# A change to a kernel

A Trainium2 kernel in Tile for eight cores. Each change is traced through the code before it is run; then its result is given, and at the end why.

## The inputs

From the reference program:

~~~python
D_MODEL = 1024
BATCH = 1
SEQ = 2048
DEPTH = 1
D_MIX = D_MODEL
D_GLA = D_MIX // 2
D_CONV = D_MIX - D_GLA
GLA_HEADS = 4
GLA_DV = D_GLA // GLA_HEADS
GLA_DK = GLA_DV // 2
GLA_DQK = GLA_HEADS * GLA_DK
GLA_LOWRANK = 16
GATE_NORMALIZER = 16.0
CHUNK = 64
CONF_KERNEL = 31
CONF_GROUPS = 4
FFN_HIDDEN = 2816
FFN_KERNEL = 3
N_MOD = 6
EPS = 1e-6
SPLITS = (GLA_DQK, 2 * GLA_DQK, 2 * GLA_DQK + D_GLA, 2 * GLA_DQK + 2 * D_GLA,
          2 * GLA_DQK + 2 * D_GLA + GLA_LOWRANK)
IN_COLS = 2 * GLA_DQK + 2 * D_GLA + GLA_LOWRANK + 2 * D_CONV
kernel_name = "hymba_gla_conformer_convffn_adaln"
_drawn_inputs = setup_float32
def setup_float32(seed: int = 0) -> dict:
    key = jax.random.key(0)
    ks = jax.random.split(key, 22)
    def nrm(k, shape, scale):
        return jax.random.normal(k, shape, jnp.float32) * scale
    F2 = 2 * FFN_HIDDEN
    return {
        "x": nrm(ks[0], (BATCH, SEQ, D_MODEL), 1.0),
        "c": nrm(ks[1], (BATCH, D_MODEL), 1.0),
        "ada_w": nrm(ks[2], (DEPTH, D_MODEL, N_MOD * D_MODEL), D_MODEL ** -0.5),
        "ada_b": nrm(ks[3], (DEPTH, N_MOD * D_MODEL), 0.02),
        "norm1_g": 1.0 + nrm(ks[4], (DEPTH, D_MODEL), 0.02),
        "w_in": nrm(ks[5], (DEPTH, D_MODEL, IN_COLS), D_MODEL ** -0.5),
        "w_alpha": nrm(ks[6], (DEPTH, GLA_LOWRANK, GLA_DQK), GLA_LOWRANK ** -0.5),
        "b_alpha": nrm(ks[7], (DEPTH, GLA_DQK), 0.1),
        "gla_norm_g": 1.0 + nrm(ks[8], (DEPTH, GLA_DV), 0.02),
        "conf_dw_w": nrm(ks[9], (DEPTH, CONF_KERNEL, D_CONV), CONF_KERNEL ** -0.5),
        "conf_dw_b": nrm(ks[10], (DEPTH, D_CONV), 0.02),
        "conf_gn_g": 1.0 + nrm(ks[11], (DEPTH, D_CONV), 0.02),
        "conf_gn_b": nrm(ks[12], (DEPTH, D_CONV), 0.02),
        "conf_pw_w": nrm(ks[13], (DEPTH, D_CONV, D_CONV), D_CONV ** -0.5),
        "conf_pw_b": nrm(ks[14], (DEPTH, D_CONV), 0.02),
        "w_out": nrm(ks[15], (DEPTH, D_MIX, D_MODEL), D_MIX ** -0.5),
        "norm2_g": 1.0 + nrm(ks[16], (DEPTH, D_MODEL), 0.02),
        "w_up": nrm(ks[17], (DEPTH, D_MODEL, F2), D_MODEL ** -0.5),
        "ffn_dw_w": nrm(ks[18], (DEPTH, FFN_KERNEL, F2), FFN_KERNEL ** -0.5),
        "ffn_dw_b": nrm(ks[19], (DEPTH, F2), 0.02),
        "w_down": nrm(ks[20], (DEPTH, FFN_HIDDEN, D_MODEL), FFN_HIDDEN ** -0.5),
        "final_g": 1.0 + nrm(ks[21], (D_MODEL,), 0.02),
    }
def setup_float32(seed=0):
    import zlib
    import numpy as np
    out = dict(_drawn_inputs(seed))
    spreads = {}
    factors = {'norm1_g': 3.88,
     'gla_norm_g': 7.395,
     'conf_dw_b': 27.143,
     'conf_gn_g': 64.0,
     'conf_gn_b': 64.0,
     'conf_pw_b': 57.264,
     'norm2_g': 13.232,
     'ffn_dw_b': 14.087,
     'final_g': 7.694}
    for name, (base, spread) in spreads.items():
        noise = np.random.default_rng([zlib.crc32(name.encode()), seed]).standard_normal(out[name].shape)
        drawn = base * np.exp(spread * noise) if base else spread * noise
        out[name] = __import__('jax').numpy.asarray(drawn.astype(out[name].dtype))
    for name, factor in factors.items():
        out[name] = (out[name] * factor).astype(out[name].dtype)
    return out
def setup_inputs():
    return {k: jnp.asarray(v).astype(jnp.bfloat16) for k, v in setup_float32(0).items()}
~~~

## The kernel

This version passes the check below. Parts that the changes do not touch are left out, as marked.

~~~python
import concourse.bass as bass
from concourse import mybir
from concourse.kernels.custom_comms.operand import get_peer_info
from concourse.libnrt import ArmIdentity
from concourse.masks import make_identity
BF = mybir.dt.bfloat16
F32 = mybir.dt.float32
AF = mybir.ActivationFunctionType
OP = mybir.AluOpType
P = 128
EPS = 1e-6
NT = 288
# ... lines 13 to 16 left out
def kernel(tc, ins, outs):
    nc = tc.nc
    out = outs[0]
    x = ins["x"][0]
    V, A, G, T, S = nc.vector, nc.scalar, nc.gpsimd, nc.tensor, nc.sync
# ... lines 22 to 25 left out
    with ExitStack() as es:
        wp = es.enter_context(tc.sbuf_pool(name="wp", bufs=1))
        lp = es.enter_context(tc.sbuf_pool(name="lp", bufs=1))
        ps = es.enter_context(tc.psum_pool(name="ps", bufs=6))
        mid = tc.sbuf_pool(name="mid", bufs=1)
        mp = mid.__enter__()
        es.enter_context(tc.manual_schedule(engines={ET.PE, ET.Activation, ET.SP, ET.DVE, ET.Pool}))
        def bank(name, shape=None, dtype=F32):
            return ps.tile(shape or [P, 512], dtype, tag="bank", name=name)
        def abank(name, shape=None, dtype=F32):
            return ps.tile(shape or [P, 512], dtype, tag="abank", bufs=2, name=name)
        ev1 = lp.tile([P, 8, 2], F32, name="ev1")
        ev2 = lp.tile([P, 8, 4], F32, name="ev2")
        ev3 = mp.tile([P, 8, 256], BF, name="ev3")
        ev0 = mp.tile([P, 8, 2], F32, name="ev0")
        ev4 = lp.tile([P, 8, 16], BF, name="ev4")
        kp_ = lambda v: v.rearrange("(k p) -> k p", p=P)
        R1 = lp.tile([20, P], BF, name="R1")
        w_in = ins["w_in"][0].rearrange("(k p) f -> p k f", p=P)
        ada = ins["ada_w"][0].rearrange("(k p) f -> p k f", p=P)
        ada1 = wp.tile([P, 8, 256], BF, tag="wup", bufs=6, name="ada1")
        xo = mp.tile([P, 2, 1024], BF, tag="a4", name="xo")
        xh = mp.tile([HALO, 1024], BF, name="xh")
        wal = lp.tile([P, 8, 32], BF, name="wal")
        walpha = lp.tile([P, 256], BF, name="walpha")
        G.memset(wal[:], 0.0)
        G.memset(walpha[:], 0.0)
        A.dma_start(out=R1[0:8, :], in_=kp_(ins["c"][0]))
        A.preload_act_table_set("silu_and_others")
        A.dma_start(out=R1[8:16, :], in_=kp_(ins["norm1_g"][0]))
        A.dma_start(out=R1[18:20, :], in_=kp_(ins["b_alpha"][0]))
        S.dma_start(out=xo[:, 0, :], in_=x[bass.ds(pid * 256, P), :])
        S.dma_start(out=ada1[:], in_=ada[:, :, bass.ds(pid * 256, 256)])
        S.dma_start(out=R1[16:18, :], in_=kp_(ins["ada_b"][0, bass.ds(pid * 256, 256)]))
        hrow = ((pid + 7) % 8) * 256 + 224
        S.dma_start(out=xh[:], in_=x[bass.ds(hrow, HALO), :])
# ... lines 62 to 67 stand in the diff
        for nm, n in (("norm2_g", 8), ("gla_norm_g", 1), ("conf_dw_b", 4), ("conf_gn_g", 4),
                      ("conf_gn_b", 4), ("conf_pw_b", 4), ("ffn_dw_b", 44)):
            small.append((R2[r0:r0 + n, :], kp_(ins[nm][0])))
            r0 += n
        fdw = ins["ffn_dw_w"][0].rearrange("t (k p) -> t k p", p=P)
        small.append((R2[69:113, :], fdw[2]))
        small.append((R2[113:121, :], kp_(ins["final_g"])))
        R3 = lp.tile([92, P], BF, name="R3")
        small.append((R3[88:92, :], kp_(ins["ada_b"][0, bass.ds(pid * 512 + 2048, 512)])))
        small.append((R3[0:88, :], fdw[0:2].rearrange("t k p -> (t k) p")))
        Q = lp.tile([P, 4, 32], BF, name="Q")
        cw = ins["conf_dw_w"][0]
        for m in range(8):
            n = 4 if m < 7 else 3
            small.insert(0, (Q[16 * m:16 * m + 16, 0:n, :], cw[4 * m:4 * m + n, :].rearrange("s (g c) -> g s c", c=32)))
        small.reverse()
        def smalls(n):
            for _ in range(min(n, len(small))):
                d, sr = small.pop()
                S.dma_start(out=d, in_=sr)
        sync = mybir.DependencyInfo(mybir.DependencyClass.Sync, mybir.DependencyReason.DATA)
        issued = []
        queue = []
        wu = []
        for j in range(2):
            t = wp.tile([P, 8, 2, 256], BF, tag=f"t{2 + j}", name=f"wu{j}")
            queue.append((t[:, :, 1, :], w_in[:, :, 2064 + 256 * j:2064 + 256 * j + 256]))
            queue.append((t[:, :, 0, :], w_in[:, :, 1552 + 256 * j:1552 + 256 * j + 256]))
            wu.append(t)
        wv = wp.tile([P, 8, 512], BF, tag="t1", name="wv")
        for j in range(2):
            queue.append((wv[:, :, 256 * j:256 * j + 256], w_in[:, :, 512 + 256 * j:768 + 256 * j]))
        ada2 = wp.tile([P, 8, 512], BF, tag="wup", bufs=6, name="ada2")
        for j in range(2):
            queue.append((ada2[:, :, 256 * j:256 * j + 256], ada[:, :, bass.ds(pid * 512 + 2048 + 256 * j, 256)]))
        wg = wp.tile([P, 8, 512], BF, tag="t4", name="wg")
        for j in range(2):
            queue.append((wg[:, :, 256 * j:256 * j + 256], w_in[:, :, 1024 + 256 * j:1280 + 256 * j]))
        wpw = wp.tile([P, 4, 512], BF, tag="t5", name="wpw")
        queue.append((wpw[:], ins["conf_pw_w"][0].rearrange("(k p) f -> p k f", p=P)))
        wo = wp.tile([P, 8, 1024], BF, tag="wo", name="wo")
        wosrc = ins["w_out"][0].rearrange("(k p) f -> p k f", p=P)
        for j in (2, 3, 0, 1):
            queue.append((wo[:, 2 * j:2 * j + 2, :], wosrc[:, 2 * j:2 * j + 2, :]))
        wusrc = ins["w_up"][0].rearrange("(k p) f -> p k f", p=P)
        wdsrc = ins["w_down"][0].rearrange("(k p) f -> p k f", p=P)
        wup, wd = [], []
        def need_up(j):
            t = wp.tile([P, 8, 2, 256], BF, tag="wup", bufs=6, name=f"wup{j}")
            queue.append((t[:, :, 0, :], wusrc[:, :, 256 * j:256 * j + 256]))
            queue.append((t[:, :, 1, :], wusrc[:, :, 2816 + 256 * j:2816 + 256 * j + 256]))
            wup.append(t)
        def need_down(j):
            n = 4 if j < 5 else 2
            t = wp.tile([P, n, 1024], BF, tag=f"t{j}", name=f"wd{j}")
            for hf in range(n // 2):
                queue.append((t[:, 2 * hf:2 * hf + 2, :], wdsrc[:, 4 * j + 2 * hf:4 * j + 2 * hf + 2, :]))
            wd.append(t)
        def bulk(n, after=None, ahead=3):
            for _ in range(n):
                dst, src = queue.pop(0)
                ld = S.dma_start(out=dst, in_=src)
                if after is not None:
                    tc.add_manual_dep(ld.ins, after.ins.name, sync, reason="order of loads")
                elif len(issued) >= ahead:
                    tc.add_manual_dep(ld.ins, issued[-ahead].ins.name, sync, reason="order of loads")
                issued.append(ld)
        ident = lp.tile([P, P], BF, name="ident")
        make_identity(nc, ident[:])
        G.memset(Q[:], 0.0)
        warm = lp.tile([P, 256], BF, name="warm")
        V.memset(warm[:], 0.0)
        onesf = lp.tile([P, 256], F32, name="onesf")
        nhalf = lp.tile([P, 3], F32, name="nhalf")
# ... lines 142 to 144 left out
        ones = lp.tile([P, P], BF, name="ones")
        V.memset(ones[:], 1.0 / 128.0)
        epsb = lp.tile([P, 1], F32, name="epsb")
        V.memset(epsb[:], EPS)
        tab = lp.tile([P, 32], F32, name="tab")
# ... lines 150 to 153 left out
        rmask = lp.tile([P, 8], F32, name="rmask")
        V.tensor_copy(rmask[:], tab[:, bass.ds(8 - vpid, 8)])
        onehot = lp.tile([P, 8], F32, name="onehot")
        V.tensor_copy(onehot[:], tab[:, bass.ds(24 - vpid, 8)])
        V.memset(onesf[:], 1.0)
        cent = lp.tile([P, P], BF, name="cent")
        V.tensor_scalar(cent[:], ident[:], -1.0 / 128.0, None, op0=OP.add)
        D4 = lp.tile([P, 32], BF, name="D4")
        for s in range(4):
            V.tensor_copy(D4[32 * s:32 * s + 32, :], ident[32 * s:32 * s + 32, 32 * s:32 * s + 32])
        with tc.collective(replica_groups=GROUPS, shared_outs=[ev0[:], ev1[:], ev2[:], ev3[:], ev4[:]], sems=5) as cc:
            def transpose_rows(R, n, name):
                pt = bank(name + "p", [P, 128], BF)
                T.transpose(pt[:, 0:n], R[0:n, :], ident[0:n, 0:n])
                return pt
            rp = bank("rp", [P, 128], BF)
            wb = bank("wb", [P, 264])
            def warmup(n):
                for _ in range(n):
                    T.matmul(wb[:, 0:256], lhsT=ident[:], rhs=warm[:], start=True, stop=True, skip_group_check=True)
            T.transpose(rp[:, 64:72], R1[0:8, :], ident[0:8, 0:8])
            warmup(8)
            cact = lp.tile([P, 8], BF, name="cact")
# ... lines 177 to 180 left out
            xT = lp.tile([P, 8, 256], BF, name="xT")
            def stat(t):
                n = P if t < 2 else HALO
                src = xo[:, t, :] if t < 2 else xh[:]
                A.activation(junk[0:n, :], src, AF.Square, accum_out=ss[0:n, t:t + 1])
            def scale(t):
                n = P if t < 2 else HALO
                c = slice(t, t + 1)
                V.tensor_scalar(rst[0:n, c], ss[0:n, c], 1.0 / 1024.0, EPS, op0=OP.mult, op1=OP.add)
                G.tensor_tensor(rst[0:n, c], rst[0:n, c], nhalf[0:n, c], op=OP.pow)
            def diag(t):
                n = P if t < 2 else HALO
                c = slice(t, t + 1)
                V.tensor_scalar(DH[0:n, t, 0:n], ident[0:n, 0:n], rst[0:n, c], None, op0=OP.mult)
            def raw(t):
                pt = abank("xtp", [P, 8, P], BF)
                for k in range(8):
                    T.transpose(pt[:, k, :], xo[:, t, k * P:(k + 1) * P], ident[:])
                return pt
            pt0 = raw(0)
            stat(0)
# ... lines 202 to 208 stand in the diff
                for k in range(8):
                    T.matmul(m1p[:, j:j + 1], lhsT=ada1[:, k, j * P:(j + 1) * P], rhs=cact[:, k:k + 1],
                             start=(k == 0), stop=(k == 7), skip_group_check=True)
            T.transpose(rp[:, 0:20], R1[0:20, :], ident[0:20, 0:20])
            c1 = lp.tile([P, 12], F32, name="c1")
            V.tensor_copy(c1[:], rp[:, 8:20])
            m1 = lp.tile([P, 2], F32, name="m1")
# ... lines 216 to 221 stand in the diff
            pt1 = raw(1)
            stat(1)
            scale(1)
# ... lines 225 to 231 stand in the diff
            for q in range(4):
                S.dma_start(out=walpha[32 * q:32 * q + 16, :], in_=ins["w_alpha"][0])
            for _ in range(6):
# ... lines 235 to 241 stand in the diff
                             rhs=DH[:, t, :], start=True, stop=True, skip_group_check=True)
                else:
                    T.matmul(xns[k][:, 0:HALO], lhsT=xh[:, k * P:(k + 1) * P], rhs=DH[0:HALO, 2, 0:HALO],
                             start=True, stop=True, skip_group_check=True)
            def fill(k, n):
# ... lines 247 to 263 stand in the diff
            nbal = lp.tile([P, 2], F32, name="nbal")
            V.tensor_scalar(nbal[:], c1[:, 10:12], -1.0, None, op0=OP.mult)
            hT = mp.tile([P, 8, NT], BF, tag="hT", name="hT")
            for k in range(8):
                if k % 2:
                    A.activation(hT[:, k, :], xns[k][:, 0:NT], AF.Identity, bias=ev1f[:, k:k + 1], scale=a1[:, k:k + 1])
                else:
                    V.tensor_scalar(hT[:, k, :], xns[k][:, 0:NT], a1[:, k:k + 1], ev1f[:, k:k + 1], op0=OP.mult, op1=OP.add)
            own = slice(HALO, NT)
            cmask = lp.tile([P, P], BF, name="cmask")
            G.memset(cmask[:], 1.0)
            G.affine_select(out=cmask[:], in_=cmask[:], compare_op=OP.is_ge, fill=0.0, base=0, pattern=[[1, P]],
                            channel_multiplier=-1)
            G.memset(cmask[0:64, 64:128], 0.0)
            def proj(pt_ap, w, cols, tok):
                for k in range(8):
                    T.matmul(pt_ap, lhsT=w[:, k, cols], rhs=hT[:, k, tok], start=(k == 0), stop=(k == 7))
            kp = abank("kp", [P, 2, 256])
            for k in range(8):
                for j in range(2):
                    T.matmul(kp[:, j, :], lhsT=wqk[:, k, 256 + j * P:384 + j * P], rhs=hT[:, k, own],
                             start=(k == 0 and j == 0), stop=(k == 7), skip_group_check=True)
            alp = bank("alp", [P, 256])
            for kk in range(2):
                for q in range(4):
                    T.matmul(alp[32 * q:32 * q + 32, :], lhsT=wal[:, 4 * kk + q, :], rhs=hT[:, 4 * kk + q, own],
                             start=(kk == 0), stop=(kk == 1), tile_position=(0, 32 * q), skip_group_check=True)
            alr = mp.tile([P, 256], BF, tag="alr", name="alr")
            A.copy(alr[:], alp[:])
            lg = bank("lg", [P, 2, 256])
            qpp = abank("qpp", [P, 2, 256])
            proj(qpp[:, 0, :], wqk, slice(0, P), own)
            for j in range(2):
                T.matmul(lg[:, j, :], lhsT=walpha[:, j * P:(j + 1) * P], rhs=alr[:], start=True, stop=True)
            proj(qpp[:, 1, :], wqk, slice(P, 2 * P), own)
            sp = mp.tile([P, 2, 256], F32, tag="sp", name="sp")
            GF = mp.tile([P, 2, 256], F32, name="GF")
            for j in range(2):
                A.activation(sp[:, j, :], lg[:, j, :], AF.Softplus, bias=nbal[:, j:j + 1], scale=-1.0)
                V.tensor_tensor_scan(GF[:, j, :], onesf[:], sp[:, j, :], 0.0, op0=OP.mult, op1=OP.add)
# ... lines 304 to 307 left out
            V.tensor_tensor(D1[:], GF8, ref.to_broadcast([P, 8, 64]), op=OP.subtract)
            snd0 = mp.tile([P, 2], F32, name="snd0")
            G.tensor_copy(snd0[:].unsqueeze(2), GF[:, :, 255:256])
            inc0 = cc.remote_dma_broadcast_einops(ev0[:], snd0[:], remote_sem=cc.sems[4], repeat="R p f -> S p R f")
# ... lines 312 to 314 left out
            G.memset(prev[:], 0.0)
            GF4 = GF[:].rearrange("p j (c t) -> p j c t", t=64)
            G.tensor_copy(prev[:, :, 1:4], GF4[:, :, 0:3, 63])
            prv = prev[:].rearrange("p j c -> p (j c)").unsqueeze(2)
            smv = [sm[:, i, :].unsqueeze(2) for i in range(4)]
            G.tensor_tensor(smv[0], ref, prv, op=OP.subtract)
            G.tensor_copy(smv[1], ref)
            G.tensor_tensor(smv[2], last, ref, op=OP.subtract)
            G.tensor_tensor(smv[3], last, prv, op=OP.subtract)
# ... lines 324 to 334 left out
            bc = lambda i: sme[:, i, :].unsqueeze(2).to_broadcast([P, 8, 64])
# ... lines 336 to 339 left out
            def uproj(ct):
                gp = bank("gp", [P, NT])
# ... lines 342 to 366 left out
            WC = mp.tile([P, 8, 16, 32], BF, tag="WC", name="WC")
# ... lines 368 to 478 left out
            inc3 = cc.remote_dma_broadcast_einops(ev3[:], snd[:], remote_sem=cc.sems[2], repeat="R p f -> S p R f")
# ... lines 480 to 488 left out
            inc2 = cc.remote_dma_broadcast_einops(ev2[:], m2[:], remote_sem=cc.sems[1], repeat="R p f -> S p R f")
# ... lines 490 to 494 left out
            gt1, sh2, sc2, gt2 = ev2f[:, 0:8], ev2f[:, 8:16], ev2f[:, 16:24], ev2f[:, 24:32]
            bulk(4, ahead=2)
            scT = mp.tile([P, 2, 2, 2, P], BF, tag="scT", name="scT")
            for par in range(2):
# ... lines 499 to 505 left out
                V.tensor_tensor(scT[:, par].rearrange("p j t i -> p (j t) i"), sc[:].rearrange("p j t i -> p (j t) i"),
                                cmask[:].unsqueeze(1).to_broadcast([P, 4, P]), op=OP.mult)
# ... lines 508 to 516 left out
            def gate(j, par):
                if par == 0:
                    gps[j] = bank("gp2", [P, 2, 256])
                h = 2 * j + par
                proj(gps[j][:, par, :], wg, slice(h * P, (h + 1) * P), own)
                if par:
                    V.tensor_copy(sg[:, j], gps[j][:])
            oT = [abank("oT0", [P, 2, 256]), abank("oT1", [P, 2, 256])]
            Sb = mp.tile([P, 2, P], BF, tag="alr", name="Sb")
            def o_intra():
                for par in range(2):
                    for j in range(2):
                        h = 2 * j + par
                        for t in range(2):
                            T.matmul(oT[par][:, j, t * P:(t + 1) * P], lhsT=vv[:, t, h * P:(h + 1) * P],
                                     rhs=scT[:, par, j, t, :], start=(j == 0 and t == 0), stop=False,
                                     skip_group_check=True)
            def o_local():
                for par in range(2):
                    rows = slice(64 * par, 64 * par + 64)
                    for j in range(2):
                        for c in range(1, 4):
                            T.matmul(oT[par][:, j, 64 * c:64 * c + 64], lhsT=Lb[rows, j, c - 1, :],
                                     rhs=qe[rows, j, 64 * c:64 * c + 64], start=False, stop=False,
                                     tile_position=(64 * par, 0), skip_group_check=True)
            def combine():
                sbp = bank("sbp", [P, 2, P])
                for j in range(2):
                    for r in range(7):
                        T.matmul(sbp[:, j, :], lhsT=dg[:, j, r, :], rhs=ev3[:, r, j * P:(j + 1) * P],
                                 start=(j == 0 and r == 0), stop=(r == 6), skip_group_check=True)
                V.tensor_copy(Sb[:], sbp[:])
            def o_prior():
                for par in range(2):
                    rows = slice(64 * par, 64 * par + 64)
                    for j in range(2):
                        T.matmul(oT[par][:, j, :], lhsT=Sb[rows, j, :], rhs=qi[rows, j, :], start=False, stop=(j == 1),
                                 tile_position=(64 * par, 0), skip_group_check=True)
# ... lines 555 to 568 left out
            yT = mp.tile([P, 8, 256], BF, tag="b4", name="yT")
            pps = [bank("pp", [P, 2, 256]) for _ in range(2)]
            for k in range(4):
                for co in range(4):
                    T.matmul(pps[co // 2][:, co % 2, :], lhsT=wpw[:, k, co * P:(co + 1) * P], rhs=su[:, k, :],
                             start=(k == 0 and co % 2 == 0), stop=(k == 3), skip_group_check=True)
                if k == 0:
                    o_prior()
            osq = [mp.tile([P, 512], BF, tag=f"e{par}", name="sqq") for par in range(2)]
            oTf = [oT[par][:].rearrange("p a b -> p (a b)") for par in range(2)]
            V.tensor_copy(osq[0][:], oTf[0])
            V.tensor_tensor(osq[0][:], osq[0][:], osq[0][:], op=OP.mult)
            A.activation(osq[1][:], oTf[1], AF.Square)
            A.preload_act_table_set("natural_log_exp_and_others")
# ... lines 583 to 591 stand in the diff
            for par in range(2):
                T.matmul(vaos[par][:], lhsT=ones[:], rhs=osq[par][:], start=True, stop=True)
            lno = [mp.tile([P, 512], F32, tag="ln", bufs=2, name="lno") for _ in range(2)]
            for par in range(2):
                A.activation(lno[par][:], vaos[par][:], AF.Ln, bias=epsb[:])
            for par in range(2):
                A.activation(lno[par][:], lno[par][:], AF.Exp, scale=-0.5)
                on = mp.tile([P, 2, 256], BF, tag="cn", bufs=2, name="on")
                V.scalar_tensor_tensor(on[:].rearrange("p a b -> p (a b)"), oTf[par], glag, lno[par][:],
                                       op0=OP.mult, op1=OP.mult)
                yv = yT[:, 0:4, :].rearrange("p (j a) t -> p j a t", a=2)[:, :, par, :]
                V.tensor_tensor(yv, on[:], sg[:, :, par, :], op=OP.mult)
            for j in range(6):
                need_up(j)
                if j % 2:
                    need_down(j // 2)
            bulk(len(queue))
            x1T = lp.tile([P, 8, 256], BF, name="x1T")
# ... lines 610 to 679 stand in the diff
            V.tensor_reduce(hsum[:], hsel[:].rearrange("p r f -> p f r"), axis=mybir.AxisListType.X, op=OP.add)
            V.tensor_copy(h2T[:, :, 0:2], hsum[:].rearrange("p (a b) -> p a b", b=2))
        mid.__exit__(None, None, None)
        fp = es.enter_context(tc.sbuf_pool(name="fp", bufs=1, reuse_waits="tile"))
# ... lines 684 to 692 stand in the diff
                need_down(j // 2)
# ... lines 694 to 722 stand in the diff
                        w = wup[i // 2]
                        for k in range(8):
                            T.matmul(z[:], lhsT=w[:, k, gv, (i % 2) * P:(i % 2 + 1) * P], rhs=h2T[:, k, :],
                                     start=(k == 0), stop=(k == 7))
                    f = i + 22 * gv
                    za = fp.tile([P, 256], BF, tag="za", bufs=4, name="za")
                    A.activation(za[:], z[:, 2:258], AF.Identity, bias=fb[:, f:f + 1], scale=fw2[:, f:f + 1])
                    zb = fp.tile([P, 256], BF, tag="zb", bufs=4, name="zb")
                    V.scalar_tensor_tensor(zb[:], z[:, 1:257], fw1[:, f:f + 1], za[:], op0=OP.mult, op1=OP.add)
                    zc = fp.tile([P, 256], BF, tag="zc", bufs=4, name="zc")
                    V.scalar_tensor_tensor(zc[:], z[:, 0:256], fw0[:, f:f + 1], zb[:], op0=OP.mult, op1=OP.add)
                    zs.append(zc)
                sz = fp.tile([P, 256], BF, tag="sz", bufs=3, name="sz")
                if i > 0:
                    A.activation(psz[0][:], psz[1][:], AF.Silu)
                    product()
# ... lines 739 to 745 stand in the diff
            product()
            A.preload_act_table_set("natural_log_exp_and_others")
            LO, NP = (0, 128, 208), (128, 80, 48)
            rows = out[0].rearrange("(r q) d -> q r d", q=256)
            ov = [rows[LO[t]:LO[t] + NP[t]] for t in range(3)]
            HS = [slice(0, 512), slice(512, 1024)]
            PARTS = (4, 4, 4)
            BASE = (0, 4, 8)
            def deliver(t, o):
                n = PARTS[t]
                w = 1024 // n
                for arm in tc.SwitchCoreId([ET.Pool, ET.SP], n=128):
                    rank = arm.logical % 8
                    home = where[arm.logical - rank]
                    if rank:
                        to = get_peer_info(arm.pa, home)
                        for i in range(n):
                            cs = slice(i * w % 512, i * w % 512 + w)
                            cc.remote_dma(ev[t][i * w // 512][:, rank, cs], o[:, i * w:i * w + w],
                                          remote_sem=cc.sems[BASE[t] + i], pid=to.peer_pid,
                                          routing_id=to.peer_routing_id, dma_engine_mask=to.peer_dma_mask)
                    else:
                        S.dma_start(out=ov[t][:, 0, :], in_=o[:])
                        if t == 0:
                            cc.wait_entry_barrier(synchronizes=[e[:] for p_ in ev5 for e in p_])
                        inc = sum(bin(get_peer_info(where[arm.logical + q], home).peer_dma_mask).count("1")
                                  for q in range(1, 8))
                        for i in range(n):
                            cs = slice(i * w % 512, i * w % 512 + w)
# ... lines 775 to 806 stand in the diff
                    for n, d in enumerate(ds):
                        T.matmul(st[t, g][:, n, :], lhsT=wd[hid // 4][:, hid % 4, d * P:(d + 1) * P], rhs=gT[:, hid, tok],
                                 start=(hid == 0 and n == 0), stop=(hid == 21), skip_group_check=True)
            def piece_residual(t, g):
                tok = slice(LO[t], LO[t] + NP[t])
# ... lines 812 to 822 stand in the diff
                        V.scalar_tensor_tensor(xq[:, d, :], st[t, g][:, n, :], gt2[:, d:d + 1], x1T[:, d, tok],
                                               op0=OP.mult, op1=OP.add)
                A.activation(qq[:, a, :], xq[:, a, :], AF.Square)
                V.tensor_tensor(xw[:, a, :], xq[:, a, :], fgT[:, a].unsqueeze(2).to_broadcast([P, len(ds), NP[t]]), op=OP.mult)
            def piece_sum(t, g):
                _, qq, xw = st[t]
# ... lines 829 to 837 stand in the diff
                r = fp.tile([NP[t], 1], F32, name=f"r{t}")
                A.activation(r[:], st[t, "s"][:], AF.Ln, bias=epsb[0:NP[t], :], scale=0.125)
                A.activation(r[:], r[:], AF.Exp, scale=-0.5)
                o = fp.tile([NP[t], 1024], BF, name=f"o{t}")
                w = 1024 // PARTS[t]
                for i in range(0, 512, w):
                    V.tensor_scalar(o[:, i:i + w], xt[0][:, i:i + w], r[:], None, op0=OP.mult)
                    A.activation(o[:, 512 + i:512 + i + w], xt[1][:, i:i + w], AF.Copy, scale=r[:])
                deliver(t, o)
            for i in range(17, 20):
                down(0, i)
            piece_down(1, 0, range(1))
# ... lines 850 to 857 stand in the diff
            piece_down(2, 0, range(9))
            piece_sum(1, 0)
            piece_sum(1, 1)
            piece_finish(1)
            piece_down(2, 0, range(9, 22))
            piece_residual(2, 0)
            piece_down(2, 1, range(22))
            piece_sum(2, 0)
            piece_residual(2, 1)
            piece_sum(2, 1)
            piece_finish(2)
~~~

## The check

Each version is built for the chip and then run in the instruction-level simulator with its race detector on. The run must end, and the outputs must be finite and agree with the reference within bounds. A version can fail by a data race, a semaphore race, a deadlock, NaN or inf, wrong values, a read of memory that it has not written, or a refusal by the build. The simulator fills memory that was never written with NaN and refuses most reads of bytes that still belong to an earlier tile. Tile gives a tile its slot at its first write; tiles of one tag take their slots in the order in which the code first writes them, while other ready work may be reordered; a deadlock over slots is found when the kernel is built.

## Change 1, to the kernel above

~~~diff
--- before.py
+++ after.py
@@ -62,6 +62,7 @@
         S.dma_start(out=xo[:, 1, :], in_=x[bass.ds(pid * 256 + P, P), :])
         S.dma_start(out=wal[:, :, 0:16], in_=w_in[:, :, 1536:1552])
         wqk = wp.tile([P, 8, 512], BF, tag="t0", name="wqk")
+        S.dma_start(out=wqk[:, 0:4, 256:512], in_=w_in[:, 0:4, 256:512])
         R2 = lp.tile([121, P], BF, name="R2")
         small = []
         r0 = 0
@@ -202,7 +203,6 @@
             scale(0)
             A.copy(xT[:, 0:4, 0:P], pt0[:, 0:4, :])
             diag(0)
-            V.tensor_copy(xT[:, 4:8, 0:P], pt0[:, 4:8, :])
             warmup(3)
             m1p = wb[:, 256:258]
             for j in range(2):
@@ -216,6 +216,7 @@
             m1i = V.tensor_tensor(m1[:], m1p, c1[:, 8:10], op=OP.add)
             inc1 = cc.remote_dma_broadcast_einops(ev1[:], m1[:], remote_sem=cc.sems[0], repeat="R p f -> S p R f")
             cc.wait_inc(cc.sems[0], inc1, acquire=[ev1[:]])
+            V.tensor_copy(xT[:, 4:8, 0:P], pt0[:, 4:8, :])
             stat(2)
             scale(2)
             diag(2)
@@ -225,7 +226,7 @@
             V.tensor_copy(xT[:, 0:4, P:2 * P], pt1[:, 0:4, :])
             diag(1)
             V.tensor_copy(xT[:, 4:8, P:2 * P], pt1[:, 4:8, :])
-            queue.insert(0, (wqk[:, :, 256:512], w_in[:, :, 256:512]))
+            queue.insert(0, (wqk[:, 4:8, 256:512], w_in[:, 4:8, 256:512]))
             bulk(1, after=m1i)
             queue.insert(0, (wqk[:, :, 0:256], w_in[:, :, 0:256]))
             bulk(1)
@@ -235,7 +236,7 @@
                 bulk(1)
                 smalls(3)
             smalls(30)
-            xns = [(bank if k > 1 else abank)("xnp") for k in range(8)]
+            xns = [(bank if k < 6 else abank)("xnp") for k in range(8)]
             def xnorm(k, t):
                 if t < 2:
                     T.matmul(xns[k][:, HALO + t * P:HALO + (t + 1) * P], lhsT=xo[:, t, k * P:(k + 1) * P],
@@ -247,17 +248,16 @@
                 for _ in range(n):
                     T.matmul(xns[k][:, NT:512], lhsT=ident[:], rhs=warm[:, 0:512 - NT], start=True, stop=True,
                              skip_group_check=True)
-            for k in (2, 3, 4, 5, 6, 7):
-                xnorm(k, 0)
-            for k in (2, 3, 4, 5, 6, 7):
-                xnorm(k, 2)
-            fill(7, 3)
-            for k in (0, 1):
-                xnorm(k, 0)
-                xnorm(k, 2)
-            for k in range(8):
+            for t in (0, 2):
+                for k in range(6):
+                    xnorm(k, t)
+            fill(5, 3)
+            for k in range(6):
                 xnorm(k, 1)
-            fill(7, 4)
+            for k in (6, 7):
+                for t in (0, 2, 1):
+                    xnorm(k, t)
+            fill(7, 1)
             ev1f = ev1[:].rearrange("p r f -> p (r f)")
             a1 = lp.tile([P, 8], F32, name="a1")
             V.scalar_tensor_tensor(a1[:], ev1f[:, 8:16], 1.0, c1[:, 0:8], op0=OP.add, op1=OP.mult)
@@ -583,9 +583,6 @@
             for co in range(4):
                 src = pps[co // 2][:, co % 2, :]
                 V.tensor_scalar(yT[:, 4 + co, :], src, pwb[:, co:co + 1], None, op0=OP.add)
-            gt2b = lp.tile([P, 1024], BF, name="gt2b")
-            gt2c = mp.tile([P, 8, P], BF, tag="WC", name="gt2c")
-            G.tensor_copy(gt2c[:], gt2.unsqueeze(2).to_broadcast([P, 8, P]))
             a2 = lp.tile([P, 8], F32, name="a2")
             V.scalar_tensor_tensor(a2[:], sc2, 1.0, n2g, op0=OP.add, op1=OP.mult)
             vaos = [bank("vao") for _ in range(2)]
@@ -610,70 +607,103 @@
             x1q = mp.tile([P, 8, 256], BF, tag="a4", name="x1q")
             yp = [bank(f"yp{d}", [P, 2, 256]) for d in range(4)]
             msp = bank("msp", [P, 256])
-            gb = bank("gb", [P, 1024], BF)
-            def yproj(d, ks):
+            def yproj(d, ks, tok):
                 for k in ks:
-                    T.matmul(yp[d // 2][:, d % 2, :], lhsT=wo[:, k, d * P:(d + 1) * P], rhs=yT[:, k, :],
+                    T.matmul(yp[d // 2][:, d % 2, tok], lhsT=wo[:, k, d * P:(d + 1) * P], rhs=yT[:, k, tok],
                              start=(d % 2 == 0 and k == 4), stop=(k == 3), skip_group_check=True)
-            def mean_square(d):
-                T.matmul(msp[:], lhsT=ones[:], rhs=x1q[:, order[d], :], start=(d == 0), stop=(d == 7))
             for k in range(4, 8):
                 for d in range(8):
-                    yproj(d, (k,))
+                    yproj(d, (k,), slice(0, 256))
             order = (0, 2, 4, 6, 1, 3, 5, 7)
-            for n, d in enumerate(order):
-                yproj(d, range(0, 4))
-                V.scalar_tensor_tensor(x1T[:, d, :], yp[d // 2][:, d % 2, :], gt1[:, d:d + 1], xT[:, d, :],
-                                       op0=OP.mult, op1=OP.add)
-                A.activation(x1q[:, d, :], x1T[:, d, :], AF.Square)
-            xp = abank("x1p", [P, 1024], BF)
-            def x1_transpose(ds):
-                for d in ds:
-                    T.transpose(xp[:, d * P:(d + 1) * P], x1T[:, d, 0:P], ident[:])
-            for n in range(6):
-                mean_square(n)
-            x1_transpose(order[:3])
-            mean_square(6)
-            x1_transpose(order[3:4])
-            mean_square(7)
-            x1_transpose(order[4:8])
-            for e in range(8):
-                T.transpose(gb[:, e * P:(e + 1) * P], gt2c[:, e, :], ident[:])
+            forder = (0, 2, 4, 6, 1, 3, 5, 7)
+            TH = (slice(0, P), slice(P, 2 * P))
             ln2 = mp.tile([P, 256], F32, tag="ln", bufs=2, name="ln2")
-            A.activation(ln2[:], msp[:], AF.Ln, bias=epsb[:], scale=0.125)
             rs2 = mp.tile([P, 256], BF, tag="alr", name="rs2")
-            A.activation(rs2[:], ln2[:], AF.Exp, scale=-0.5)
             h2T = lp.tile([P, 8, 258], BF, name="h2T")
             hm = mp.tile([P, 8, 256], BF, tag="hT", name="hm")
             hl = lp.tile([P, 8, 2], BF, name="hl")
             hlf = lp.tile([P, 8, 2], F32, name="hlf")
-            def h2(d):
-                V.tensor_tensor(hm[:, d, :], x1T[:, d, :], rs2[:], op=OP.mult)
+            def out_proj(d, h):
+                tok = TH[h]
+                yproj(d, range(0, 4), tok)
+                V.scalar_tensor_tensor(x1T[:, d, tok], yp[d // 2][:, d % 2, tok], gt1[:, d:d + 1], xT[:, d, tok],
+                                       op0=OP.mult, op1=OP.add)
+            def square(d, h):
+                A.activation(x1q[:, d, TH[h]], x1T[:, d, TH[h]], AF.Square)
+            def mean_square(h):
+                for n, d in enumerate(order):
+                    T.matmul(msp[:, TH[h]], lhsT=ones[:], rhs=x1q[:, d, TH[h]], start=(n == 0), stop=(n == 7),
+                             skip_group_check=True)
+            def rstd2(h):
+                A.activation(ln2[:, TH[h]], msp[:, TH[h]], AF.Ln, bias=epsb[:], scale=0.125)
+                A.activation(rs2[:, TH[h]], ln2[:, TH[h]], AF.Exp, scale=-0.5)
+            def h2m(d, h):
+                V.tensor_tensor(hm[:, d, TH[h]], x1T[:, d, TH[h]], rs2[:, TH[h]], op=OP.mult)
+            def h2a(d, h):
+                dst = h2T[:, d, 2 + P * h:2 + P * h + P]
                 if d % 2:
-                    A.activation(h2T[:, d, 2:258], hm[:, d, :], AF.Identity, bias=sh2[:, d:d + 1], scale=a2[:, d:d + 1])
+                    A.activation(dst, hm[:, d, TH[h]], AF.Identity, bias=sh2[:, d:d + 1], scale=a2[:, d:d + 1])
                 else:
-                    V.tensor_scalar(h2T[:, d, 2:258], hm[:, d, :], a2[:, d:d + 1], sh2[:, d:d + 1], op0=OP.mult, op1=OP.add)
-            V.tensor_tensor(hm[:, 1, :], x1T[:, 1, :], rs2[:], op=OP.mult)
-            A.activation(h2T[:, 1, 2:258], hm[:, 1, :], AF.Identity, bias=sh2[:, 1:2], scale=a2[:, 1:2])
-            h2(0)
+                    V.tensor_scalar(dst, hm[:, d, TH[h]], a2[:, d:d + 1], sh2[:, d:d + 1], op0=OP.mult, op1=OP.add)
+            pre = []
+            def pre_up(h, k, n):
+                i, gv = n // 2, n % 2
+                T.matmul(pre[n][:, 2 + P * h:2 + P * h + P], lhsT=wup[i // 2][:, k, gv, (i % 2) * P:(i % 2 + 1) * P],
+                         rhs=h2T[:, k, 2 + P * h:2 + P * h + P], start=(k == 0 and h == 0), stop=(k == 7),
+                         skip_group_check=True)
+            for d in order:
+                out_proj(d, 0)
+                square(d, 0)
+            for n in range(3):
+                out_proj(order[n], 1)
+                square(order[n], 1)
+            mean_square(0)
+            rstd2(0)
+            for n in range(3, 8):
+                out_proj(order[n], 1)
+                if n == 5:
+                    h2m(0, 0)
+                if n == 6:
+                    h2a(0, 0)
+                square(order[n], 1)
+            for d in (2, 1, 4, 3, 6, 5, 7):
+                h2m(d, 0)
+                if d % 2 == 0:
+                    h2a(d, 0)
+            h2a(1, 0)
+            h2a(3, 0)
+            for n in range(5):
+                pre.append(bank("z", [P, 258]))
+            for m, k in enumerate(forder):
+                if m == 2:
+                    mean_square(1)
+                if m == 6:
+                    rstd2(1)
+                    h2a(5, 0)
+                    h2a(7, 0)
+                for n in range(5):
+                    pre_up(0, k, n)
+            h2m(0, 1)
             V.tensor_tensor(hlf[:], x1T[:, :, 254:256], rs2[:, 254:256].unsqueeze(1).to_broadcast([P, 8, 2]), op=OP.mult)
+            h2a(0, 1)
             V.tensor_tensor(hlf[:], hlf[:], a2[:].unsqueeze(2).to_broadcast([P, 8, 2]), op=OP.mult)
+            h2m(2, 1)
             V.tensor_tensor(hl[:], hlf[:], sh2.unsqueeze(2).to_broadcast([P, 8, 2]), op=OP.add)
             inc4 = cc.remote_dma_broadcast_einops(ev4[:], hl[:].rearrange("p a b -> p (a b)"), remote_sem=cc.sems[3],
                                                   repeat="R p f -> S p R f")
             cc.wait_inc(cc.sems[3], inc4, acquire=[ev4[:]])
-            for d in (3, 2, 5, 4, 7, 6):
-                h2(d)
-            A.copy(gt2b[:], gb[:])
+            h2a(2, 1)
+            for d in (1, 4, 3, 6, 5, 7):
+                h2m(d, 1)
+                h2a(d, 1)
             A.preload_act_table_set("silu_and_others")
-            pre = []
-            for n in range(4):
-                pre.append(bank("z", [P, 258]))
+            for k in forder:
+                for n in range(5):
+                    pre_up(1, k, n)
+            pre.append(bank("z", [P, 258]))
             for k in range(8):
-                for n in range(4):
-                    i, gv = n // 2, n % 2
-                    T.matmul(pre[n][:, 2:258], lhsT=wup[i // 2][:, k, gv, (i % 2) * P:(i % 2 + 1) * P], rhs=h2T[:, k, 2:258],
-                             start=(k == 0), stop=(k == 7), skip_group_check=True)
+                for h in range(2):
+                    pre_up(h, k, 5)
             hsel = lp.tile([P, 8, 16], F32, name="hsel")
             V.tensor_tensor(hsel[:], ev4[:], onehot[:].unsqueeze(2).to_broadcast([P, 8, 16]), op=OP.mult)
             hsum = lp.tile([P, 16], F32, name="hsum")
@@ -684,9 +714,6 @@
         ev5 = [[fp.tile([P, 8, 512], BF, name=f"ev5_{t}{h}") for h in range(2)] for t in range(2)]
         ev = [[e[:] for e in ev5[0]], [e[0:80] for e in ev5[1]], [e[80:128] for e in ev5[1]]]
         gT = fp.tile([P, 22, 256], BF, name="gT")
-        x1k = fp.tile([P, 1024], BF, name="x1k")
-        fgb = fp.tile([P, 1024], BF, name="fgb")
-        S.dma_start(out=fgb[:], in_=ins["final_g"][:].partition_broadcast(P))
         for j in range(6, 11):
             need_up(j)
             if j % 2:
@@ -694,29 +721,24 @@
         need_down(5)
         bulk(len(queue))
         with tc.collective(replica_groups=GROUPS, shared_outs=[e[:] for p_ in ev5 for e in p_], sems=12) as cc:
-            for n in range(4):
+            for n in range(6):
                 i, gv = n // 2, n % 2
                 for k in range(8):
                     T.matmul(pre[n][:, 0:2], lhsT=wup[i // 2][:, k, gv, (i % 2) * P:(i % 2 + 1) * P], rhs=h2T[:, k, 0:2],
                              start=False, stop=(k == 7), skip_group_check=True)
             dp = {}
-            def down_half(t, hid, hh):
-                T.matmul(dp[t][hh][:], lhsT=gT[:, hid, t * P:(t + 1) * P],
-                         rhs=wd[hid // 4][:, hid % 4, hh * 512:(hh + 1) * 512],
-                         start=(hid == 0), stop=(hid == 21))
             def down(t, hid):
-                down_half(t, hid, 0)
-                down_half(t, hid, 1)
+                for d in range(8):
+                    T.matmul(dp[t][d // 4][:, d % 4, :], lhsT=wd[hid // 4][:, hid % 4, d * P:(d + 1) * P],
+                             rhs=gT[:, hid, 0:P], start=(hid == 0 and d % 4 == 0), stop=(hid == 21), skip_group_check=True)
             pend = []
-            V.tensor_copy(x1k[:, 0:512], xp[:, 0:512])
-            A.copy(x1k[:, 512:1024], xp[:, 512:1024])
             def product():
                 i, sz, zc = pend.pop(0)
                 G.tensor_tensor(gT[:, i, :], sz[:], zc[:], op=OP.mult)
             for i in range(22):
                 zs = []
                 for gv in range(2):
-                    if i < 2:
+                    if i < 3:
                         z = pre[2 * i + gv]
                     else:
                         z = bank("z", [P, 258])
@@ -739,7 +761,7 @@
                 psz = (sz, zs[0])
                 pend.append((i, sz, zs[1]))
                 if i == 3:
-                    dp[0] = [abank("d00"), abank("d01")]
+                    dp[0] = [abank("d00", [P, 4, P]), abank("d01", [P, 4, P])]
                 if i >= 5:
                     down(0, i - 5)
             A.activation(psz[0][:], psz[1][:], AF.Silu)
@@ -775,32 +797,11 @@
                             src = ev[t][i * w // 512][:, :, cs]
                             cc.wait_inc(cc.sems[BASE[t] + i], inc, acquire=[src])
                             S.dma_start(out=ov[t][:, 1:8, i * w:i * w + w], in_=src[:, 1:8, :])
-            def first():
-                x2 = fp.tile([P, 1024], BF, name="x2")
-                s2 = fp.tile([P, 2], F32, name="s2")
-                xg = fp.tile([P, 1024], BF, name="xg")
-                tms = [fp.tile([P, 512], BF, tag="tm", bufs=2, name="tm") for _ in range(2)]
-                jk = fp.tile([P, 512], BF, name="jk")
-                r = fp.tile([P, 1], F32, name="r0")
-                for hh in range(2):
-                    V.tensor_tensor(tms[hh][:], dp[0][hh][:], gt2b[:, HS[hh]], op=OP.mult)
-                for hh in range(2):
-                    V.tensor_tensor(x2[:, HS[hh]], tms[hh][:], x1k[:, HS[hh]], op=OP.add)
-                    A.activation(jk[:], x2[:, HS[hh]], AF.Square, accum_out=s2[:, hh:hh + 1])
-                V.tensor_tensor(xg[:, HS[0]], x2[:, HS[0]], fgb[:, HS[0]], op=OP.mult)
-                V.tensor_scalar(r[:], s2[:, 0:1], 1.0 / 1024.0, EPS, op0=OP.mult, op1=OP.add)
-                V.tensor_tensor(xg[:, HS[1]], x2[:, HS[1]], fgb[:, HS[1]], op=OP.mult)
-                A.activation(r[:], s2[:, 1:2], AF.Ln, bias=r[:], scale=1.0 / 1024.0)
-                A.activation(r[:], r[:], AF.Exp, scale=-0.5)
-                o = fp.tile([P, 1024], BF, name="o0")
-                for hh in range(2):
-                    V.tensor_scalar(o[:, HS[hh]], xg[:, HS[hh]], r[:], None, op0=OP.mult)
-                deliver(0, o)
-            DG = (range(0, 6), range(6, 8))
-            st = {}
+            DG = {0: (range(0, 4), range(4, 8)), 1: (range(0, 6), range(6, 8)), 2: (range(0, 6), range(6, 8))}
+            st = {(0, 0): dp[0][0], (0, 1): dp[0][1]}
             def piece_down(t, g, hids):
                 tok = slice(LO[t], LO[t] + NP[t])
-                ds = DG[g]
+                ds = DG[t][g]
                 if (t, g) not in st:
                     st[t, g] = bank("dq", [P, len(ds), NP[t]])
                 for hid in hids:
@@ -812,11 +813,16 @@
                 if g == 0:
                     st[t] = [fp.tile([P, 8, NP[t]], BF, name=f"{nm}q{t}") for nm in ("x", "s", "w")]
                 xq, qq, xw = st[t]
-                ds = DG[g]
+                ds = DG[t][g]
                 a = slice(ds[0], ds[-1] + 1)
                 if g == 0:
                     tq = fp.tile([P, len(ds), NP[t]], BF, name=f"tq{t}")
                     V.tensor_tensor(tq[:], st[t, g][:], gt2[:, a].unsqueeze(2).to_broadcast([P, len(ds), NP[t]]), op=OP.mult)
+                    V.tensor_tensor(xq[:, a, :], tq[:], x1T[:, a, tok], op=OP.add)
+                elif t == 0:
+                    tq = fp.tile([P, len(ds), NP[t]], BF, name="tq3")
+                    for n, d in enumerate(ds):
+                        A.activation(tq[:, n, :], st[t, g][:, n, :], AF.Copy, scale=gt2[:, d:d + 1])
                     V.tensor_tensor(xq[:, a, :], tq[:], x1T[:, a, tok], op=OP.add)
                 else:
                     for n, d in enumerate(ds):
@@ -829,9 +835,9 @@
                 if g == 0:
                     st[t, "s"] = bank("sp2", [NP[t], 1])
                     st[t, "x"] = [bank("xt", [NP[t], 512], BF) for _ in range(2)]
-                for d in DG[g]:
+                for d in DG[t][g]:
                     T.matmul(st[t, "s"][:], lhsT=qq[:, d, :], rhs=ones[:, 0:1], start=(d == 0), stop=(d == 7))
-                for d in DG[g]:
+                for d in DG[t][g]:
                     T.transpose(st[t, "x"][d // 4][:, (d % 4) * P:(d % 4 + 1) * P], xw[:, d, :], ident[:])
             def piece_finish(t):
                 xt = st[t, "x"]
@@ -850,8 +856,13 @@
             down(0, 20)
             piece_down(1, 0, range(1, 3))
             down(0, 21)
-            first()
-            piece_down(1, 0, range(3, 22))
+            piece_residual(0, 0)
+            piece_residual(0, 1)
+            piece_down(1, 0, range(3, 12))
+            piece_sum(0, 0)
+            piece_sum(0, 1)
+            piece_finish(0)
+            piece_down(1, 0, range(12, 22))
             piece_residual(1, 0)
             piece_down(1, 1, range(22))
             piece_residual(1, 1)
~~~

### Trace

1. Hunks in order.
 - 62: new DMA into `wqk[:, 0:4, 256:512]`.
 - 202/216: the V copy of `pt0[:, 4:8, :]` moves behind `cc.wait_inc(cc.sems[0], ...)`.
 - 225: the queued k half becomes `wqk[:, 4:8, 256:512]`.
 - 235/247: `xns[0..5]` take tag `bank`, `xns[6..7]` take `abank`; the matmuls are reordered.
 - 583: `gt2b`, `gt2c` go.
 - 610: out projection, mean square, `h2T` and `pre` run by token halves; `gb`, `xp` go; `pre` grows from 4 to 6 tiles.
 - 684/694: `x1k`, `fgb` go; the first two columns are done for six tiles; `down` gives transposed output.
 - 739: `dp[0]` becomes two `[P, 4, P]` tiles.
 - 775 to 850: `first()` goes; piece 0 uses the `piece_*` functions.

2. Is all of `wqk` written before use? The k columns 256:512 come from the early DMA for k 0..3 and the queued one for k 4..7. The q columns come from `queue.insert(0, (wqk[:, :, 0:256], ...))`. The pieces are disjoint and cover 8 × 512. The tile is created one line above the new DMA.

3. Could the moved copy hang or lose `pt0`? `m1` and the send are issued before it, and neither reads `xT`. `pt0` and `pt1` hold the two `abank` slots. `xns[6]`, the third `abank` tile, waits for both halves of `pt0` to be read; `xns[7]` waits for `pt1`. The V copies stand earlier in the code than any `xns[6]` matmul and need nothing from one. If the wait sits on V, it depends on peers' `m1`, which is sent before it. No cycle.

4. `xns` in `bank`: six slots, with `rp` and `wb` among the earlier tiles. `rp` is last read by the `c1` copy, `wb` by the `m1` add; both precede the xnorm block. First writes go k = 0..5, the same as tile order, then 6 and 7. Columns are 32:160 for t=0, 160:288 for t=1 and 0:32 for t=2, adding up to 0:288. Every matmul has `start=True` and nothing accumulates, so clearing bits in the bank leaves finished data alone, as the Trainium skill's PSUM page states. `fill(5,3)` and `fill(7,1)` write 288:512 with 224 columns of `warm`, which has 256. Closed.

5. Out projection flags. For k=4, d=0 has `start` and clears the bank of `yp[0]`; d=1 finds its bits clear and overwrites 256 columns. k=5..7 add. Then k=0..3 add to 128-column halves, eight contributions per element in all. The V read of one half and the PE write of the next share a bank, but belong to one PSUM tile, for which Tile serializes same-bank accesses of two engines.

6. `msp`: `mean_square(0)` starts at n=0 and adds eight terms into 0:128. `mean_square(1)` starts again and clears the whole bank's bits. Does that spoil half 0? Only bits are cleared, half 0 is finished, and `rstd2(0)` is issued earlier and reads it. Half 1 overwrites and then adds seven. Both halves of `x1q` are squared on A before their use.

7. Slots at `pre`. Four `yp` and `msp` use five of six `bank` slots. `pre[0]` takes the sixth, and `pre[1..4]` need `yp` released. The last readers of `yp` are the V operations of `out_proj(order[n], 1)`, issued before and independent of `pre`. `msp` stays live through `rstd2(1)`: 5 + 1 = 6. `pre[5]` is first written after the h=1 loop, so it waits only for the Ln of `rstd2(1)`, which waits for `mean_square(1)` at m=2. That sits on PE after `pre_up(0, 0, ...)` and `pre_up(0, 2, ...)`, whose inputs `h2a(0,0)` and `h2a(2,0)` are on V ahead. No loop closes.

8. Are the h2 halves present at each read? `forder` is 0,2,4,6,1,3,5,7. Even d are filled in the V loop; 1 and 3 before the `pre` loop; 5 and 7 at m=6, just before `pre_up(0, 5, n)`. For h=1, d=0 and 2 are explicit, then 1,4,3,6,5,7, all before the h=1 loop. On A, `rstd2(1)` precedes `h2a(5,0)`; its only PE input is issued at m=2, ahead of k=5. Closed.

9. `pre` flags: k=0,h=0 starts and clears the bank, setting bits on 2:130. h=1,k=0 finds 130:258 clear and overwrites; k=2 and later add. Columns 0:2 get `start=False` in the later block, for n to 5, and also find clear bits at k=0. `pre[5]` alternates h within k with only the first matmul starting, so it behaves alike. Weights for n=5 are `wup[1]`, which is loaded.

10. The `hl` path: `hlf` reads `rs2[:, 254:256]` and all `x1T`; `rstd2(1)` and every half-1 `out_proj` come before. `hl` is sent and awaited on unchanged semaphore 3.

11. FFN loop: i=0..2 use `pre[0..5]`; i=3 asks `bank("z")` for the slot of `pre[0]`, whose A and V readers run at i=0. `wup[6]` waits for the last use of an earlier `wup`; those matmuls are queued on PE and need only `ev4`, not later S loads. A suspicion over the S queue therefore fails.

12. `dp[0]`: 4 × 128 fp32 is 2 KiB, one bank. `down` starts at hid=0 for d=0 and d=4, each in its own bank; d=1..3 and 5..7 find clear bits. i=5..21 give hid 0..16; the later calls give 17..21. `oT` holds `abank` before that and is last read by the `on` operations, long before i=3; `xp` no longer stands between.

13. Piece 0: `DG[0]` splits 0..3 and 4..7, matching `dp[0][0]` and `dp[0][1]`. Keys `(0,0)`, `(0,1)`, `0`, `(0,"s")` and `(0,"x")` do not collide. `tq0` and `tq3` are written before read. The Copy with a per-partition scale reads PSUM on A, which is legal. `piece_sum` writes `[128,1]` and two 1 KiB transposed banks; 1/128 times 0.125 gives 1/1024, followed by eps, the formula of the removed `first()`. `fgT` holds the final gain used for pieces 1 and 2.

14. Tail slots: `dq` for (1,0), `sp2` and two `xt` make four; `piece_finish(0)` releases three through V and A work issued before `dq` (1,1). Then (2,0) and the next `sp2` and `xt` follow; their waits point backwards only. Space: about 8 KiB added per partition (`xq0`, `sq0`, `wq0` 2 KiB each, `tq0` and `tq3` 1 KiB each) against 11 KiB removed in `fp` and 2 KiB of `gt2b`.

15. Removed names: are `gt2b`, `gb`, `xp`, `x1k`, `fgb`, `first` still read? The printed lines show no remaining use. `deliver(0, o)` now comes from `piece_finish(0)` with `o0` as `[128, 1024]` and `PARTS[0] = 4`, so semaphores 0..3 stay unchanged. `DG` is indexed by t everywhere shown.

16. Weighing: no fault followed to an end. The riskiest access is the five `pre` tiles written while `msp` is live, closed by `pre.append(bank("z", [P, 258]))` for the sixth standing after `rstd2(1)` and the h=1 loop. The forecast is a pass, the remaining doubt being unseen lines and the slot order.

Verdict before the run: it passes the check (chance of passing: 86 in 100).

### Result

The version passed the check.

## Why change 1 passed

A near version read memory that it had not written, or went out of bounds:

~~~text
concourse.bass_interp.WorkerFailure: Worker process crashed during simulation: 1 (exit code 1), 2 (exit code 1), 3 (exit code 1), 4 (exit code 1), 5 (exit code 1), 6 (exit code 1), 7 (exit code 1), 8 (exit code 1)
Worker 1 raised RuntimeError: Attempt to read data for sbuf tensor h2T_1062 (id: 118) accessed memory that's uninitialized
(The other workers' errors are in this exception's `raised`, and on stderr.)
~~~

From that version to this one:

~~~diff
--- before.py
+++ after.py
@@ -678,9 +678,10 @@
                 if m == 2:
                     mean_square(1)
+                if m == 6:
+                    rstd2(1)
+                    h2a(5, 0)
+                    h2a(7, 0)
                 for n in range(5):
                     pre_up(0, k, n)
-            rstd2(1)
-            h2a(5, 0)
-            h2a(7, 0)
             h2m(0, 1)
             V.tensor_tensor(hlf[:], x1T[:, :, 254:256], rs2[:, 254:256].unsqueeze(1).to_broadcast([P, 8, 2]), op=OP.mult)
~~~

The place that the near version broke is the `pre` loop. `forder` is 0, 2, 4, 6, 1, 3, 5, 7, and `pre_up(0, k, n)` reads `h2T[:, k, 2 + P * h:2 + P * h + P]`, so trips m = 6 and m = 7 read rows 5 and 7 of half 0. Rows 0, 2, 4 and 6 are written earlier by the `h2a` calls for even d; rows 1 and 3 by `h2a(1, 0)` and `h2a(3, 0)`.

Rows 5 and 7 have one writer each, and the passing version issues both under `if m == 6:`, ahead of `pre_up(0, 5, n)`.

The near version left `rstd2(1)`, `h2a(5, 0)` and `h2a(7, 0)` behind the loop. The matmuls for k = 5 then stood in the code before any write of those bytes, so no earlier writer existed to wait for. The message says that a read of `h2T_1062` met uninitialized memory; it names no instruction, but of the writes to `h2T` the differing lines move only those of rows 5 and 7 of half 0, so the reader is one of the matmuls for k = 5 or k = 7, and those for k = 5 stand first in the code. The rule comes from the code's order and the message: a tile read depends only on writes traced before it.

The placement cannot lock up either. `rstd2(1)` precedes the two writes on the Scalar engine and needs `mean_square(1)`, which PE receives at m = 2. The near version on a chip: not run.

The trace in hindsight. The forecast was right. Step 8 decided it: it listed who fills each row and placed 5 and 7 "at m=6, just before `pre_up(0, 5, n)`", the very placement that the near version lacks. Step 7 supplied the other half, that `mean_square(1)` stands at m = 2 on PE.

Step 10 is false where it says that `hlf` reads "all `x1T`": the read is `x1T[:, :, 254:256]`, two columns of each of the eight blocks, and only half-1 writes cover them. Step 8 is loose where it says that even d "are filled in the V loop": d = 0 is filled earlier, by `h2a(0, 0)` under `if n == 6:` in the out-projection loop, and the loop after it fills 2, 4 and 6.

Step 3 left open whether the wait "sits on V"; `cc.wait_inc` holds no engine by default, so the moved V copy, which does not use `ev1`, does not wait for it. Step 13's account of `fgT` rests on left-out lines. The pass settles the slot-order and left-out-line doubts of step 16 for the simulator.

To carry over. When a loop of matmuls is moved up among the writes of its operand, list for each trip which call writes the row it reads, and check that the call stands before that trip in the code.
